# A change to a kernel

A Trainium2 kernel in Tile. Each change is traced through the code before it is run; then its result is given, and at the end why.

## The inputs

From the reference program:

~~~python
D_MODEL = 1024
BATCH = 1
SEQ = 1024
DEPTH = 1
DEC_BATCH = 1
DEC_SEQ = 32
PAST_LEN = 512
CHUNK = 64
D_MIX = D_MODEL
D_CONV = D_MIX // 2
D_RET = D_MIX - D_CONV
N_RET_HEADS = 4
HEAD_DIM = D_RET // N_RET_HEADS
CONV_WIDTH = 31
D_FF = 2816
ROPE_THETA = 10000.0
EPS = 1e-6
D_IN = 2 * D_CONV + 4 * D_RET
kernel_name = "hybrid_conformer_retention_stream_step"
_first_inputs = setup_inputs
_narrow_inputs = setup_inputs
~~~

The reference program's inputs, by name, type and shape:

~~~text
x_prompt: float32 [1, 1024, 1024]
x_sample: float32 [1, 32, 1024]
state_conv: float32 [1, 1, 30, 512]
state_ret: float32 [1, 1, 4, 128, 128]
ffn1_norm_pre: float32 [1, 1024]
ffn1_w_gate: float32 [1, 1024, 2816]
ffn1_w_up: float32 [1, 1024, 2816]
ffn1_w_down: float32 [1, 2816, 1024]
ffn1_norm_post: float32 [1, 1024]
mix_norm_pre: float32 [1, 1024]
w_in: float32 [1, 1024, 3072]
conv_w: float32 [1, 31, 512]
conv_b: float32 [1, 512]
conv_ln_g: float32 [1, 512]
conv_ln_b: float32 [1, 512]
ret_gn_g: float32 [1, 512]
w_out: float32 [1, 1024, 1024]
mix_norm_post: float32 [1, 1024]
ffn2_norm_pre: float32 [1, 1024]
ffn2_w_gate: float32 [1, 1024, 2816]
ffn2_w_up: float32 [1, 1024, 2816]
ffn2_w_down: float32 [1, 2816, 1024]
ffn2_norm_post: float32 [1, 1024]
~~~

## The kernel

This version passes the check below. Parts that the changes do not touch are left out, as marked.

~~~python
import heapq
from contextlib import ExitStack
import numpy as np
import concourse.bass as bass
import concourse.tile as tile
from concourse import mybir
from concourse._compat import with_exitstack
F32 = mybir.dt.float32
F32R = mybir.dt.float32r
AF = mybir.ActivationFunctionType
ALU = mybir.AluOpType
P = 128
D = 1024
KD = D // P
FF = 2816
NF = FF // P
NP = NF // 2
TS = 32
TP = 1024
T = TS + TP
PAST = 512
Q = 264
HT = 2 * Q
GAP = 30
NCV = 4
CW = 31
H = 4
EPS = 1e-6
GAMMA = [1.0 - 2.0 ** (-5 - h) for h in range(H)]
NG, GW = 6, 88
RCH = [[(0, TS), (32, 124), (156, 124), (280, 124), (404, 124)],
       [(0, 106), (106, 106), (212, 106), (318, 105), (423, 105)]]
DBLK = [(0, 1), (1, 2), (3, 2), (5, 2), (7, 4)]
VEC = {}
_o = 0
for _n, _w in (("f1pre", 8), ("f1post", 8), ("mpre", 8), ("mpost", 8), ("f2pre", 8), ("f2post", 8),
               ("cw", NCV * CW), ("cb", NCV), ("lg", NCV), ("lb", NCV), ("gn", H), ("zc", H), ("ex", H)):
    VEC[_n] = _o
    _o += _w
NVEC = _o
WBUFS = 7
FBUFS = 4
TAP_STEP = 1.0
RET_DELAY = (6.0, 11.0, 4.0, 5.0)
SPREAD = 5.0
NORM_DELAY = (2.0, 3.0)
BEGIN_DELAY = 14.0
SPILL_STEP = (1.4, 2.8, 5.6, 9.0)
POST_STEP = 3.0
MAKE_STEP = (4.5, 9.0)
KEEP_DELAY = 5.0
NEXT_DELAY = (16.0, 3.0)
MM_US = 0.124
@with_exitstack
def layer_kernel(ctx: ExitStack, tc: tile.TileContext, a: dict, o: dict):
    nc = tc.nc
    PS = bass.MemoryType.PSUM
    cst = ctx.enter_context(tc.tile_pool(name="cst", bufs=1))
    tp = ctx.enter_context(tc.tile_pool(name="tp", bufs=8))
    wp = ctx.enter_context(tc.tile_pool(name="wp", bufs=WBUFS))
    fp = ctx.enter_context(tc.tile_pool(name="fp", bufs=FBUFS))
    sml = ctx.enter_context(tc.tile_pool(name="sml", bufs=2))
    psm = ctx.enter_context(tc.tile_pool(name="psm", bufs=1, space=PS))
    pss = ctx.enter_context(tc.tile_pool(name="pss", bufs=2, space=PS))
    drm = ctx.enter_context(tc.tile_pool(name="drm", bufs=1, space=bass.MemoryType.DRAM))
    vec = cst.tile([P, NVEC], F32, name="vec")
    idn = cst.tile([P, P], F32, name="idn")
    one = cst.tile([P, P], F32, name="one")
    msk = cst.tile([P, P], F32, name="msk")
    mhalf = cst.tile([P, 8], F32, name="mhalf")
    uid = [0]
    def nm(s):
        uid[0] += 1
        return f"{s}_{uid[0]}"
    now = [0.0]
    pend = []
    def at(t, fn):
        uid[0] += 1
        heapq.heappush(pend, (t, uid[0], fn))
    def later(dt, fn):
        at(now[0] + dt, fn)
    def advance(dt):
        now[0] += dt
        while pend and pend[0][0] <= now[0]:
            heapq.heappop(pend)[2]()
    def held(ins):
        if last_mm:
            tc.add_manual_dep(ins.ins, last_mm[0], mybir.DependencyInfo(
                mybir.DependencyClass.NoSync, mybir.DependencyReason.SCHED_ONLY), reason="load")
    def load(out, in_):
        held(nc.sync.dma_start(out=out, in_=in_))
    last_mm = []
    def step():
        t, _, fn = heapq.heappop(pend)
        now[0] = max(now[0], t)
        fn()
    def flush():
        while pend:
            step()
    def col(name, i):
        return vec[:, VEC[name] + i:VEC[name] + i + 1]
    def ftile(s):
        return fp.tile([P, 8, Q], F32, name=nm(s), tag="f")
    def gtile(s):
        return fp.tile([P, 8, Q], F32, name=nm(s), tag="g", bufs=2)
    def flat(x):
        return x.rearrange("p s c -> p (s c)")
    def stt(n, s, tag="st"):
        return pss.tile([P, 512], F32, name=nm(s), tag=tag)[:, :n]
    def split(x, n, dve):
        hi = wp.tile([P, 4 * P], F32R, name=nm("whi"), tag="wh")[:, :n]
        lo = wp.tile([P, 4 * P], F32R, name=nm("wlo"), tag="wl")[:, :n]
        nc.scalar.activation(hi, x[:, :n], AF.Copy)
        (nc.vector if dve else nc.gpsimd).tensor_tensor(lo, x[:, :n], hi, ALU.subtract)
        return hi, lo
    def raw():
        return wp.tile([P, 4 * P], F32, name=nm("raw"), tag="raw", bufs=5)
    def fetch(t, src, i, nk):
        nc.sync.dma_start(out=t.rearrange("p (k c) -> p k c", k=nk), in_=src[:, i])
    def prep(src, nk, kind, dve_lo, late):
        ws = []
        def seven():
            n = nk * P
            w, keep = src if isinstance(src, tuple) else (src, None)
            a11, a12, a21, a22, s2 = (raw()[:, :n] for _ in range(5))
            for t, i in ((a11, 0), (a21, 1), (a22, 2), (a12, 3)):
                fetch(t, w, i, nk)
            yield
            s1 = wp.tile([P, 4 * P], F32, name=nm("s1"), tag="s1", bufs=1)[:, :n]
            v = nc.vector
            v.tensor_tensor(s1, a21, a22, ALU.add)
            v.tensor_tensor(s2, s1, a11, ALU.subtract)
            v.tensor_tensor(a21, a11, a21, ALU.subtract)
            yield
            for p, x in enumerate((a11, s1, a12, s2, a12, a22, a21)):
                if p == 4:
                    v.tensor_tensor(a12, a12, s2, ALU.subtract)
                if keep and p in (0, 2, 5):
                    pair = []
                    for from_, t in zip(keep, ("wh", "wl")):
                        y = wp.tile([P, 4 * P], F32R, name=nm("w" + t), tag=t)
# ... lines 142 to 147 left out
        def packed():
# ... lines 149 to 156 left out
            v.tensor_tensor(s1, s3, a22, ALU.add)
            v.tensor_tensor(s2, s1, a11, ALU.subtract)
            v.tensor_tensor(s4, a12, s2, ALU.subtract)
            v.tensor_tensor(s3, a11, s3, ALU.subtract)
            yield
            for p, x in enumerate(r):
                m = min(per, 7 - p * per) * n
                hi, lo = split(x, m, p in dve_lo)
                ws.extend((hi[:, o:o + n], lo[:, o:o + n]) for o in range(0, m, n))
                yield
        def plain():
            n = nk * P
            w, kept = src if isinstance(src, tuple) else (src, ())
            t = []
            def get():
                t.append(raw()[:, :n])
                fetch(t[-1], w, (0, 3, 1, 2)[len(t) - 1], nk)
# ... lines 174 to 177 left out
            for p in range(4):
# ... lines 179 to 182 left out
                for to, x in zip(kept, pair):
                    later(KEEP_DELAY, lambda to=to, x=x, p=p: nc.sync.dma_start(out=to[:, p], in_=x.bitcast(F32)))
                yield
        def ready_made():
            for p in range(4):
                tags = ("wh", "wl") if p < 3 else ("raw", "raw")
                pair = []
                for x, t in zip(src, tags):
                    w = wp.tile([P, 4 * P], F32R, name=nm("w" + t), tag=t, **({"bufs": 5} if t == "raw" else {}))
                    load(w.bitcast(F32), x[:, p])
                    pair.append(w)
                ws.append(tuple(pair))
            yield
        return ws, {"seven": seven, "packed": packed, "plain": plain, "made": ready_made}[kind]()
    made_w, to_make = {}, []
    def kept(name):
        made_w[name] = tuple(drm.tile([P, 4, 4 * P], F32, name=nm("wm")) for _ in range(2))
        return made_w[name]
    def make_later(name, src):
        hi, lo = kept(name)
        to_make.extend((src, hi, lo, q) for q in (0, 1))
    def unit_once(name, src, visit):
        if name in made_w:
            unit(made_w[name], 4, [visit], kind="made")
        else:
            unit((src, kept(name)), 4, [visit], kind="plain")
    def make_weights(dt):
        if to_make:
            later(dt, lambda x=to_make.pop(0): make_pair(*x))
    def make_pair(src, hi, lo, q):
        n = 4 * P
        g = flat(fp.tile([P, 8, Q], F32R, name=nm("mk"), tag="g", bufs=2))
# ... lines 215 to 217 left out
        def split2():
            nc.scalar.activation(h, x.bitcast(F32), AF.Copy)
            nc.gpsimd.tensor_tensor(x, x.bitcast(F32), h, ALU.subtract)
        def store():
            for to, v in ((hi, h), (lo, x)):
                nc.sync.dma_start(out=to[:, 2 * q:2 * q + 2], in_=v.bitcast(F32).rearrange("p (a c) -> p a c", a=2))
        later(MAKE_STEP[0], split2)
        later(MAKE_STEP[1], store)
    PART = ((0, 0), (1, 0), (0, 1), (1, 1), (0, 2), (1, 3), (1, 2))
    def differences(b, d):
        v = nc.vector
        v.tensor_tensor(d[:, 0], b[:, 3], b[:, 0], ALU.subtract)
        v.tensor_tensor(d[:, 1], b[:, 2], d[:, 0], ALU.subtract)
        v.tensor_tensor(d[:, 2], b[:, 2], b[:, 3], ALU.subtract)
        v.tensor_tensor(d[:, 3], b[:, 1], d[:, 1], ALU.subtract)
    def ttiles():
        return [tp.tile([P, n, Q], F32R, name=nm(t), tag=t) for t, n in (("tah", 3), ("tal", 3), ("tbh", 4), ("tbl", 4))]
    def seven(t):
        return [(t[2 * a][:, i], t[2 * a + 1][:, i]) for a, i in PART]
    def tbuild(b, d, dst, j, kp):
        t = ttiles()
        nc.scalar.activation(t[0], b[:, 0:3], AF.Copy)
        nc.vector.tensor_tensor(t[1], b[:, 0:3], t[0], ALU.subtract)
        def rest():
            differences(b, d)
            nc.scalar.activation(t[2], d, AF.Copy)
            nc.vector.tensor_tensor(t[3], d, t[2], ALU.subtract)
            dst[j][kp] = seven(t)
        return t, rest
    def tplain(b, dst, j, kp):
        hi = tp.tile([P, 4, Q], F32R, name=nm("tbh"), tag="tbh")
        lo = tp.tile([P, 4, Q], F32R, name=nm("tbl"), tag="tbl")
        nc.scalar.activation(hi, b, AF.Copy)
        nc.vector.tensor_tensor(lo, b, hi, ALU.subtract)
        dst[j][kp] = four(hi, lo)
    def four(hi, lo):
        return [(hi[:, i], lo[:, i]) for i in (0, 3, 1, 2)]
    def pieces(f):
        return f[:, 0:4:3], f[:, 1:3]
    def bank(s, bufs):
        return psm.tile([P, 512], F32, name=nm(s), tag=s, bufs=bufs)[:, :Q]
    def ready(tj, nk):
        while len(tj) < nk or None in [tj.get(k) for k in range(nk)]:
            step()
    def visit_plain(ws, tj, nk, evict, after, between, early=False):
        blocks = [(m, s) for m in (0, 1) for s in (0, 1)]
        def part(m, s, k, ps):
            w = slice(k * P, (k + 1) * P)
            for i in (0, 1):
                (wh, wl), (xh, xl) = ws[2 * m + i], tj[k][2 * i + s]
                for n, (l, r) in enumerate(((wh, xh), (wh, xl), (wl, xh))):
                    mm = nc.tensor.matmul(ps, l[:, w], r, start=k == 0 and i == 0 and n == 0,
                                          stop=k == nk - 1 and i == 1 and n == 2)
            last_mm[:] = [mm.ins.name]
            advance(6 * MM_US)
        def out(m, s):
            return bank(*(("px", 2) if s == 0 else ("py", 1) if m else ("pz", 1)))
        if early:
            ps = {}
            for k in range(nk):
                while k not in tj:
                    step()
                for b in blocks:
                    if k == 0:
                        ps[b] = out(*b)
                    part(*b, k, ps[b])
                between()
            for b in blocks:
                evict(*b, ps[b])
        else:
            ready(tj, nk)
            for b in blocks:
                ps = out(*b)
                for k in range(nk):
                    part(*b, k, ps)
                between()
                evict(*b, ps)
        after()
    def visit(ws, tj, nk, dst, acc, after, between):
        ready(tj, nk)
        def first(to, ps):
            if acc:
                nc.vector.tensor_tensor(to, to, ps, ALU.add)
            else:
                nc.scalar.activation(to, ps, AF.Copy)
        def add(to, ps):
            nc.vector.tensor_tensor(to, to, ps, ALU.add)
        def product(p, ps, start):
            for k in range(nk):
                w = slice(k * P, (k + 1) * P)
                (wh, wl), (xh, xl) = ws[p], tj[k][p]
                for i, (l, r) in enumerate(((wh, xh), (wh, xl), (wl, xh))):
                    mm = nc.tensor.matmul(ps, l[:, w], r, start=start and k == 0 and i == 0,
                                          stop=k == nk - 1 and i == 2, skip_group_check=True)
                last_mm[:] = [mm.ins.name]
                advance(3 * MM_US)
            between()
# ... lines 315 to 322 left out
        add(dst[0], y)
        product(3, x, False)
        first(dst[1], x)
        product(4, z, False)
        add(dst[1], z)
        y = bank("py", 1)
        product(5, y, True)
        first(dst[2], y)
        product(6, x, False)
        add(dst[3], x)
        add(dst[2], x)
        after()
    program = []
    def unit(src, nk, visits, dve_lo=(), kind="seven"):
        program.append((src, nk, visits, dve_lo, kind))
    trickle = []
    def run(opening):
        made = [prep(s, nk, kind, dl, n > 0 and program[n - 1][4] == "made") for n, (s, nk, _, dl, kind) in enumerate(program)]
        made.append(([], iter(())))
        next(made[0][1])
# ... lines 343 to 346 left out
        for n, (src, nk, visits, _, kind) in enumerate(program):
# ... lines 348 to 361 left out
            def between():
                i = count[0]
                count[0] += 1
                for _ in range(plan.count(i)):
                    next(nxt, None)
                while trickle and trickle[0][0] <= now[0]:
                    trickle.pop(0)[1]()
            for before, tj, dst, acc, after in visits:
                if before:
                    before()
                if kind in ("plain", "made"):
                    visit_plain(ws, tj, nk, dst, after, between, acc)
                else:
                    visit(ws, tj, nk, dst(), acc, after, between)
            for _ in nxt:
                pass
# ... lines 378 to 380 left out
    class Norm:
        def __init__(self, n, hold=False):
            self.n, self.got, self.hold = n, 0, hold
        def add(self, x, dt=0.0, sq=None):
            def first(sq=sq):
                if sq is None:
                    sq = fp.tile([P, 4, Q], F32, name=nm("sq"), tag="sq", bufs=1)
                nc.scalar.activation(sq, x, AF.Square)
                a, b = sq[:, 0:4:2], sq[:, 1:4:2]
                if self.got:
                    nc.vector.tensor_tensor(self.ss, self.ss, a, ALU.add)
                    nc.vector.tensor_tensor(self.ss, self.ss, b, ALU.add)
                else:
                    self.ss = fp.tile([P, 2, Q], F32, name=nm("ss"), tag="ss", bufs=2)
                    nc.vector.tensor_tensor(self.ss, a, b, ALU.add)
                self.got += 1
            if dt:
                later(dt, first)
            else:
                first()
        def finish(self, inv, mul, done, dt=NORM_DELAY):
            def first():
                assert self.got == self.n
                sp = stt(8, "sp")
                for g in range(NG):
                    s, c = divmod(g * GW, Q)
                    mm = nc.tensor.matmul(sp[:GW, g:g + 1], self.ss[:, s, c:c + GW], one[:, 0:1], start=True, stop=True)
                    if self.hold:
                        held(mm)
                v = sml.tile([P, 8], F32, name=nm("v"), tag="v")[:GW, :NG]
                r = sml.tile([P, 8], F32, name=nm("r"), tag="r")
                nc.vector.tensor_scalar(v, sp[:GW, :NG], inv / mul ** 2, EPS / mul ** 2, ALU.mult, ALU.add)
                nc.gpsimd.tensor_tensor(r[:GW, :NG], v, mhalf[:GW, :NG], ALU.pow)
                def second():
                    rb = self.ss
                    for s in range(2):
                        bc = stt(Q, "bc", "op")
                        for c in range(Q // GW):
                            g = s * (Q // GW) + c
                            nc.tensor.matmul(bc[:, c * GW:(c + 1) * GW], r[:GW, g:g + 1].to_broadcast([GW, P]), idn[:GW, :GW],
                                             start=True, stop=True)
                        nc.scalar.activation(rb[:, s], bc, AF.Copy)
                    done(rb)
                later(dt[1], second)
            later(dt[0], first)
    def half(j):
        return slice(j * HT, (j + 1) * HT)
    def two(x):
        return x.rearrange("p (s c) -> p s c", s=2)
    def groups(fs):
        return [f[:, 4 * i:4 * i + 4] for f in fs for i in (0, 1)]
    def pre_norm(j, bs, nrm, g, dst, also=None, plain=False, dt=NORM_DELAY, then=lambda: None, slow=False, keep=None):
        def done(rb):
            if keep is not None:
                keep["rb"] = rb
                later(0.1, lambda: go(rb))
            else:
                go(rb)
        def go(rb):
            if also is not None:
                ex = [tp.tile([P, 4, Q], F32R, name=nm("ex"), tag=t) for t in ("tbh", "tbl")]
            rest = []
            def scaled(kp, b):
                for i, x in enumerate(pieces(b)):
                    nc.vector.scalar_tensor_tensor(x, x, col(g, 2 * kp + i), rb, ALU.mult, ALU.mult)
                if plain:
                    tplain(b, dst, j, kp)
            for kp, b in enumerate(bs):
                if slow:
                    later(SPREAD * kp, lambda kp=kp, b=b: scaled(kp, b))
                    continue
                scaled(kp, b)
                if plain:
                    continue
                if kp % 2 == 0:
                    d = gtile("df")
                t, r = tbuild(b, d[:, 4 * (kp % 2):4 * (kp % 2) + 4], dst, j, kp)
                if also is not None:
                    hi, lo = (x[:, kp] for x in ex)
                    nc.scalar.activation(hi, b[:, 3], AF.Copy)
                    nc.vector.tensor_tensor(lo, b[:, 3], hi, ALU.subtract)
                    r11, r21, r22 = ((t[0][:, i], t[1][:, i]) for i in range(3))
                    also[j][kp] = [r11, (hi, lo), r21, r22]
                    rest.append(r)
                else:
                    r()
            for i, r in enumerate(rest):
                if keep is not None:
                    later(11.0 + 3.0 * i, r)
                else:
                    r()
            then()
        nrm.finish(1.0 / D, 1.0, done, dt)
    def residual(j, res):
        xs = []
        for k in range(KD):
            t = "tah" if k % 2 else "tal"
            xs.append(tp.tile([P, 3, Q], F32, name=nm("xs"), tag=t)[:, 0:2])
            load(flat(xs[k]), res[k, :, half(j)])
        return xs
    def post_norm(j, fs, nrm, xs, g, mul, out, gpre, dst, also=None, plain=False, slow=False):
        def done(rb):
            n2 = Norm(4)
            def pair(kp, b):
                for k, y in zip((2 * kp, 2 * kp + 1), pieces(b)):
                    nc.vector.scalar_tensor_tensor(y, y, col(g, k), rb, ALU.mult, ALU.mult)
                    nc.vector.tensor_tensor(y, y, xs[k], ALU.add)
                    nc.sync.dma_start(out=two(out[k, :, half(j)]), in_=y)
                if gpre is not None:
                    n2.add(b, 1.5 if slow else 2.5)
            for kp, b in enumerate(groups(fs)):
                if slow or gpre is not None:
                    later((SPREAD if slow else 2.5) * kp, lambda kp=kp, b=b: pair(kp, b))
                else:
                    pair(kp, b)
            if gpre is not None:
                pre_norm(j, groups(fs), n2, gpre, dst, also if j == 0 else None, plain,
                         (4 * SPREAD, 4.0) if slow else NEXT_DELAY, slow=slow)
        nrm.finish(1.0 / D, mul, done, (4.0, 4.0) if slow else NORM_DELAY)
    def ffn(xt, wgu, wdn, res, gpost, out, gpre, nxt, lead, first, key):
        hth = drm.tile([NP, 2, P, 7, Q], F32, name=nm("hth"))
        htl = drm.tile([NP, 2, P, 7, Q], F32, name=nm("htl"))
        hb = {}
        def up_unit(fp_, j):
            def gate_dst():
                f = hb[fp_, j] = ftile("h")
                return [f[:, i] for i in (0, 3, 1, 2)]
            def gate_after():
                f = hb[fp_, j]
                nc.scalar.activation(f[:, 0:4], f[:, 0:4], AF.Silu)
            def up_dst():
                f = hb[fp_, j]
                return [f[:, i] for i in (4, 7, 5, 6)]
            def up_after():
                f = hb[fp_, j]
                nc.vector.tensor_tensor(f[:, 0:4], f[:, 0:4], f[:, 4:8], ALU.mult)
                spill()
            def spill():
                f = hb.pop((fp_, j))
                raw4 = fp_ >= DBLK[-1][0]
                hi = fp.tile([P, 8, Q], F32R, name=nm("hh"), tag="g", bufs=2)
                lo = fp.tile([P, 8, Q], F32R, name=nm("hl"), tag="g", bufs=2)
                def part(a, b, o):
                    nc.scalar.activation(hi[:, a:b], f[:, a + o:b + o], AF.Copy)
                    nc.vector.tensor_tensor(lo[:, a:b], f[:, a + o:b + o], hi[:, a:b], ALU.subtract)
                def store():
                    n = 4 if raw4 else 7
                    nc.sync.dma_start(out=hth[fp_, j, :, :n], in_=hi[:, :n].bitcast(F32))
                    nc.sync.dma_start(out=htl[fp_, j, :, :n], in_=lo[:, :n].bitcast(F32))
                if raw4:
                    later(SPILL_STEP[0], lambda: part(0, 4, 0))
                    later(SPILL_STEP[2], store)
                    return
                later(SPILL_STEP[0], lambda: part(0, 3, 0))
                later(SPILL_STEP[1], lambda: differences(f[:, 0:4], f[:, 4:8]))
                later(SPILL_STEP[2], lambda: part(3, 7, 1))
                later(SPILL_STEP[3], store)
            def place(m, s):
                return hb[fp_, j][:, ((0, 3), (1, 2))[m][s]]
            def gate_before():
                hb[fp_, j] = ftile("h")
            raw_x = key == 1 and fp_ == 0
            def gate_evict(m, s, ps):
                if raw_x:
                    while "rb" not in un:
                        step()
                    nc.vector.tensor_tensor(place(m, s), ps, un["rb"][:, s], ALU.mult)
                    ps = place(m, s)
                nc.scalar.activation(place(m, s), ps, AF.Silu)
            def up_evict(m, s, ps):
                if raw_x:
                    nc.vector.tensor_tensor(place(m, s), place(m, s), un["rb"][:, s], ALU.mult)
                nc.vector.tensor_tensor(place(m, s), place(m, s), ps, ALU.mult)
            if j == 0 and fp_ < lead:
                x = un if raw_x else first[j]
                return (gate_before, x, gate_evict, fp_ == 0, lambda: None), (None, x, up_evict, False, spill)
            return (None, xt[j], gate_dst, False, gate_after), (None, xt[j], up_dst, False, up_after)
        for j in (0, 1):
            for f in range(lead):
                for i in (0, 1):
                    if j == 0:
                        unit_once((key, f, i), wgu[f, i], up_unit(f, j)[i])
                    else:
                        unit((wgu[f, i], made_w[key, f, i]), 4, [up_unit(f, j)[i]], (4,))
        for f in range(lead, NP):
            vs = [up_unit(f, j) for j in (0, 1)]
            for i in (0, 1):
                v0, v1 = vs[0][i], vs[1][i]
                if f == NP - 1 and i == 1:
                    v1 = (lambda: build(0, 2, 8.0, 0.0), *v1[1:])
                unit(wgu[f, i], 4, [v0, v1])
        ys = [[], []]
        sums = [None, None]
        xs = [None, None]
        def alloc():
            for j in (0, 1):
                ys[j] += [ftile("ys"), ftile("ys")]
        hts = [[{}, {}] for _ in DBLK]
        def load_t(b, j, k):
            kp = DBLK[b][0] + k
            if b == len(DBLK) - 1:
                t = [tp.tile([P, 4, Q], F32R, name=nm(x), tag=x) for x in ("tbh", "tbl")]
                hts[b][j][k] = four(*t)
                parts = [(t[0], hth, slice(0, 4)), (t[1], htl, slice(0, 4))]
            else:
                t = ttiles()
                hts[b][j][k] = seven(t)
                parts = list(zip(t, (hth, htl, hth, htl), (slice(0, 3), slice(0, 3), slice(3, 7), slice(3, 7))))
            return [lambda x=x, n=n, src=src: load(x.bitcast(F32), src[kp, j, :, n]) for x, src, n in parts]
        def build(b, free, us, wait):
            nk = DBLK[b][1]
# ... lines 592 to 597 left out
                    def one(q=q, j=j, k=k):
                        if q == 0:
                            got[b, j, k] = load_t(b, j, k)
                        got[b, j, k][q]()
                    trickle.append((t + (us / n / parts * q if i < n else 0.0), one))
        got = {}
        for b, (k0, nk) in enumerate(DBLK):
            last = b == len(DBLK) - 1
            def dn_visit(m, j, before, b=b, last=last):
                def block(i, s):
                    return ys[j][m // 2][:, 4 * (m % 2) + ((0, 3), (1, 2))[i][s]]
                def dst():
                    return [block(i, s) for i in (0, 1) for s in (0, 1)]
                def evict(i, s, ps):
                    nc.vector.tensor_tensor(block(i, s), block(i, s), ps, ALU.add)
                def after():
                    if last:
                        if m == 0:
                            sums[j] = Norm(4)
                            xs[j] = residual(j, res)
                        sums[j].add(ys[j][m // 2][:, 4 * (m % 2):4 * (m % 2) + 4])
                        if m == 3:
                            post_norm(j, ys[j], sums[j], xs[j], gpost, 0.5, out, gpre, nxt, None, True, j == 1 and gpre is not None)
                return (before, hts[b][j], evict if last else dst, not last and b > 0, after)
            def start(b=b, nk=nk):
                if b == 0:
                    alloc()
                if b + 1 < len(DBLK):
                    us = 21 * nk * MM_US
                    build(b + 1, 8 - 2 * nk, max(5 * us, 16.0), 7 * us)
            def make_first():
                for i in range(len(to_make) if key == 1 else 0):
                    make_weights(1.0 + 7.5 * i)
            src = [wdn[m, :, :, k0:k0 + nk] for m in range(4)]
            if last:
# ... lines 633 to 638 left out
    def mixer(xt, wt):
        cd = drm.tile([NCV, P, T], F32, name="cd")
        rd = drm.tile([H, P, T], F32, name="rd")
        sd = drm.tile([H, P, P], F32, name="sd")
# ... lines 643 to 645 left out
        S = {}
        turn = {}
        def conv_unit(i, j):
            nu = HT + (CW - 1) * (2 - j)
            def before():
                f = cf[i, j] = ftile("cu")
                u = flat(f)[:, U0:U0 + nu]
                if j == 0:
                    load(u[:, 0:CW - 1], a["sconv"][:, i, :])
                    held(nc.gpsimd.memset(u[:, CW - 1 + TS:2 * (CW - 1) + TS], 0.0))
                else:
                    nc.gpsimd.tensor_copy(u[:, 0:CW - 1], cf[i])
            def evict(m, s, ps):
                f = cf[i, j]
                u = flat(f)[:, U0:U0 + nu]
                if m == 0:
                    nc.scalar.activation(f[:, s], ps, AF.Sigmoid)
                else:
                    o0 = (CW - 1) * (2 - j) + s * Q
                    c0 = TS if j == s == 0 else 0
                    nc.vector.tensor_tensor(u[:, o0 + c0:o0 + Q], f[:, s, c0:], ps[:, c0:], ALU.mult)
                    if c0:
                        nc.vector.tensor_tensor(u[:, CW - 1:CW - 1 + TS], f[:, s, :TS], ps[:, :TS], ALU.mult)
            def after():
# ... lines 670 to 672 left out
                if j == 0:
                    nc.sync.dma_start(out=o["convs"][:, i, :], in_=u[:, TS:TS + CW - 1])
                    tl = sml.tile([P, CW - 1], F32, name=nm("tl"), tag=f"tl{i}", bufs=1)
# ... lines 676 to 708 left out
        def go_on(j):
            if ("x", j) not in done:
                return
            if all(("c", i, j) in done for i in range(NCV)) and ("cn", j) not in done:
                done.add(("cn", j))
                jobs.append(lambda: conv_norm(j))
            if all(("r", h, j) in done for h in range(H)) and ("rb", j) not in done:
                done.add(("rb", j))
                jobs.append(lambda: ret_build(j))
            next_job()
        jobs, busy = [], []
        def next_job():
            if jobs and not busy:
                busy.append(1)
                later(0.5, jobs.pop(0))
        def job_done():
            busy.clear()
            next_job()
        def conv_norm(j):
# ... lines 728 to 732 left out
            s = fp.tile([P, 2, Q], F32, name=nm("cs"), tag="ss", bufs=2)
            for i in range(1, NCV):
                nc.vector.tensor_tensor(s, s if i > 1 else cs[0], cs[i], ALU.add)
            def mean():
                for b in range(2):
                    mb = stt(Q, "mb", "op")
                    nc.tensor.matmul(mb, one, s[:, b], start=True, stop=True)
                    for i in range(NCV):
                        nc.vector.scalar_tensor_tensor(cs[i][:, b], mb, -1.0 / (NCV * P), cs[i][:, b], ALU.mult, ALU.add)
                n2 = Norm(2)
                n2.add(bs[0], 3.0)
                n2.add(bs[1], 4.5)
                n2.finish(1.0 / (NCV * P), 1.0, scale, (7.0, 3.0))
            def scale(rb):
                for i in range(NCV):
                    nc.vector.tensor_tensor(cs[i], cs[i], rb, ALU.mult)
                    nc.scalar.activation(cs[i], cs[i], AF.Silu, scale=col("lg", i), bias=col("lb", i))
                    if i % 2:
                        tplain(bs[i // 2], wt, j, i // 2)
                job_done()
            later(5.0, mean)
        def ret_build(j):
            f = gtile("rf")
            for h in range(H):
                load(pieces(f[:, 4 * (h // 2):4 * (h // 2) + 4])[h % 2], two(rd[h, :, half(j)]))
            for i in (0, 1):
                tplain(f[:, 4 * i:4 * i + 4], wt, j, 2 + i)
            job_done()
        def head_unit(h, j):
            def qk_before():
                hf[h, j] = ftile("hd")
                if h == 0:
                    for x, t in (("cos", "tah"), ("sin", "tal")):
                        hf[x] = tp.tile([P, 3, Q], F32, name=nm(x), tag=t)[:, 0:2]
                        load(hf[x], two(a[x][:, half(j)]))
                hf["sw"] = [tp.tile([P, 3, Q], F32, name=nm("sw"), tag=t)[:, 0:2] for t in ("tah", "tal")]
            def qk_evict(m, s, ps):
                sw = hf["sw"][m][:, s]
                nc.scalar.activation(sw[0:64], ps[64:128], AF.Copy)
                nc.scalar.activation(sw[64:128], ps[0:64], AF.Copy)
                nc.vector.tensor_tensor(hf[h, j][:, 2 * m + s], ps, hf["cos"][:, s], ALU.mult)
            def qk_after():
                f = hf[h, j]
                for m, sw in enumerate(hf["sw"]):
                    t = f[:, 2 * m:2 * m + 2]
                    nc.vector.tensor_tensor(sw, sw, hf["sin"], ALU.mult)
                    nc.vector.tensor_tensor(t, t, sw, ALU.add)
            def vg_evict(m, s, ps):
                nc.scalar.activation(hf[h, j][:, 4 + 2 * m + s], ps, AF.Silu if m else AF.Copy)
            def vg_after():
                f = hf[h, j]
                t = {x: flat(f[:, 2 * i:2 * i + 2]) for i, x in enumerate("qkvg")}
                for c, (r0, L) in enumerate(RCH[j]):
                    retain(h, j, c, r0, L, t)
            return (qk_before, xt[j], qk_evict, False, qk_after), (None, xt[j], vg_evict, False, vg_after)
        def retain(h, j, c, r0, L, t):
            smp = j == 0 and c == 0
            rt = RET_DELAY
            q, k, v = (t[x][:, r0:r0 + L] for x in "qkv")
            def first():
                kvs = stt(3 * P, "kvs")
                kp, vp, sp = kvs[:, 0:P], kvs[:, P:2 * P], kvs[:, 2 * P:2 * P + L]
                nc.tensor.transpose(kp[:L], k, idn)
                nc.tensor.transpose(vp[:L], v, idn)
                nc.tensor.matmul(sp[:L], k, q, start=True, stop=True)
                kt = sml.tile([P, P], F32, name=nm("kt"), tag="kt")
                nc.scalar.activation(kt[:L], kp[:L], AF.Copy, scale=float(GAMMA[h] ** L))
                vt = sml.tile([P, P], F32, name=nm("vt"), tag="vt")
                nc.scalar.activation(vt[:L], vp[:L], AF.Copy, scale=vec[:L, VEC["zc"] + h:VEC["zc"] + h + 1])
                sm = sml.tile([P, P], F32, name=nm("sm"), tag="sm")
                nc.vector.tensor_tensor(sm[:L, :L], sp[:L], msk[:L, :L], ALU.mult)
                later(rt[0], lambda: second(kt, vt, sm))
            def second(kt, vt, sm):
                if smp:
                    R = sml.tile([P, P], F32, name=nm("st0"), tag="S", bufs=3)
                    load(R, a["sret"][:, h, :])
                elif j == 1 and c == 0:
                    R = sml.tile([P, P], F32, name=nm("st1"), tag="S", bufs=3)
                    load(R, sd[h])
                else:
                    R = S.get(h)
                uo = stt(2 * P, "uo", "op")
                up, op = uo[:, 0:P], uo[:, P:2 * P]
                nc.tensor.matmul(up, kt[:L], vt[:L], start=True, stop=True)
                nc.tensor.matmul(op[:L], sm[:L, :L], vt[:L], start=True, stop=R is None)
                if R is not None:
                    nc.tensor.matmul(op[:L], q, R, start=False, stop=True)
                Sn = sml.tile([P, P], F32, name=nm("S"), tag="S", bufs=3)
                if R is None:
                    nc.scalar.activation(Sn, up, AF.Copy)
                else:
                    nc.vector.scalar_tensor_tensor(Sn, R, float(GAMMA[h] ** L), up, ALU.mult, ALU.add)
                if smp:
                    nc.sync.dma_start(out=o["rets"][:, h, :], in_=Sn)
# ... lines 827 to 830 left out
                bs = sml.tile([P, 6], F32, name=nm("bs"), tag="bs")
                mv = sml.tile([P, 2], F32, name=nm("mv"), tag="mv")
                nc.vector.bn_stats(bs[:L], op[:L])
                nc.vector.bn_aggr(mv[:L], bs[:L])
                rs = sml.tile([P, 2], F32, name=nm("rs"), tag="rs")
                nc.vector.tensor_scalar(rs[:L, 0:1], mv[:L, 1:2], vec[:L, VEC["ex"] + h:VEC["ex"] + h + 1], None, ALU.add)
                nc.gpsimd.tensor_tensor(rs[:L, 1:2], rs[:L, 0:1], mhalf[:L, 0:1], ALU.pow)
                on = sml.tile([P, P], F32, name=nm("on"), tag="on")
                nc.vector.tensor_scalar(on[:L], op[:L], mv[:L, 0:1], rs[:L, 1:2], ALU.subtract, ALU.mult)
                later(rt[1], lambda: third(on))
            def third(on):
                rp = stt(L, "rp")
                nc.tensor.transpose(rp, on[:L], idn[:L, :L])
                r = t["g"][:, r0:r0 + L]
                nc.vector.scalar_tensor_tensor(r, rp, col("gn", h), r, ALU.mult, ALU.mult)
                if c == len(RCH[j]) - 1:
                    nc.sync.dma_start(out=rd[h, :, half(j)], in_=t["g"])
                    hf.pop((h, j))
                    done.add(("r", h, j))
                    go_on(j)
            at = max(now[0] + rt[2], turn.get(h, 0.0))
            turn[h] = at + rt[3]
            later(at - now[0], first)
        def free(j):
            done.add(("x", j))
            go_on(j)
        return conv_unit, head_unit, free
    def out_proj(wt, res, gpost, out, gpre, nxt, also):
        ys = [[], []]
        sums = [None, None]
        xs = []
        def o_visit(m, j):
            def before():
                if m % 2 == 0:
                    ys[j].append(ftile("ys"))
                if m == j == 0:
                    to_make.extend(to_make2)
                    for i in range(len(to_make)):
                        make_weights(20.0 + 7.0 * i)
            def evict(i, s, ps):
                nc.scalar.activation(ys[j][m // 2][:, 4 * (m % 2) + ((0, 3), (1, 2))[i][s]], ps, AF.Copy)
            def after():
                if m == 0:
                    sums[j] = Norm(4)
                    if j == 0:
                        xs[:] = [residual(0, res), residual(1, res)]
                sums[j].add(ys[j][m // 2][:, 4 * (m % 2):4 * (m % 2) + 4])
                if m == 3:
                    post_norm(j, ys[j], sums[j], xs[j], gpost, 1.0, out, gpre, nxt, also)
            return (before, wt[j], evict, False, after)
        for j in (0, 1):
            for m in range(4):
                unit_once(("wo", m), a["wo"][m], o_visit(m, j))
    x1 = drm.tile([KD, P, T], F32, name="x1")
    x2 = drm.tile([KD, P, T], F32, name="x2")
    xt = [[{}, {}] for _ in range(4)]
    nc.sync.dma_start(out=vec, in_=a["vec"])
    nc.vector.memset(one, 1.0)
    nc.vector.memset(mhalf, -0.5)
    first = [[{}, {}], [{}, {}]]
    un = {}
    def fetch_x(j, q):
        f = ftile("x")
        for k in range(4):
            to = pieces(f[:, 4 * (k // 2):4 * (k // 2) + 4])[k % 2]
            nc.sync.dma_start(out=to, in_=two(a["x"][4 * q + k, :, half(j)]))
        return f
    inp = [None, None]
    def opening():
        inp[0] = [fetch_x(0, q) for q in (0, 1)]
        nc.sync.dma_start(out=idn, in_=a["idn"])
        at(0.0, lambda: begin(0))
        at(0.0, others)
    def others():
        inp[1] = [fetch_x(1, q) for q in (0, 1)]
        nc.sync.dma_start(out=msk, in_=a["msk"])
    def begin(j):
# ... lines 908 to 911 left out
        for i, b in enumerate(bs):
            if j == 0:
                hi = tp.tile([P, 4, Q], F32R, name=nm("uh"), tag="tbh")
                lo = tp.tile([P, 4, Q], F32R, name=nm("ul"), tag="tbl")
                for n, (x, h, l) in enumerate(zip(pieces(b), pieces(hi), pieces(lo))):
                    g = col("f1pre", 2 * i + n)
                    nc.scalar.activation(h, x, AF.Copy, scale=g)
                    nc.vector.scalar_tensor_tensor(l, x, g, h, ALU.mult, ALU.subtract)
                un[i] = four(hi, lo)
            nrm.add(b, 0.0 if j == 0 else 2.0 * i, sq[i // 2][:, 4 * (i % 2):4 * (i % 2) + 4] if j == 0 else None)
        pre_norm(j, bs, nrm, "f1pre", xt[0], first[0] if j == 0 else None, False, (9.5, 2.0) if j == 0 else (12.0, 4.0),
                 (lambda: later(BEGIN_DELAY, lambda: begin(1))) if j == 0 else lambda: None, keep=un if j == 0 else None)
    win = a["win"]
    for x in "h0 c0 c1 h1".split():
# ... lines 926 to 935 left out
    def cu(i, j):
        unit_once(("win", i), win[i], conv(i, j))
    def hu(h, j):
        for i, v in enumerate(head(h, j)):
            unit_once(("win", 4 + 2 * h + i), win[4 + 2 * h + i], v)
    for j in (0, 1):
        for x in ("h0", "c0", "c1", "h1", "c2", "h2", "c3", "h3") if j == 0 else ("c0", "c1", "h0", "c2", "h1", "c3", "h2", "h3"):
            (cu if x[0] == "c" else hu)(int(x[1]), j)
        src, nk, ((b, tj, dst, acc, after),), dl, pl = program[-1]
        def then(after=after, j=j):
            after()
            free(j)
        program[-1] = (src, nk, [(b, tj, dst, acc, then)], dl, pl)
# ... lines 949 to 952 left out
def constants():
# ... lines 954 to 963 left out
    ex = EPS * g[None, :] ** (-2.0 * (i[:, None] + 1.0))
    f = lambda v: np.ascontiguousarray(v, dtype=np.float32)
    return dict(
        cos=f(np.concatenate([cos, cos])), sin=f(np.concatenate([-sin, sin])),
        msk=f(msk), idn=f(np.eye(P)),
    ), f(np.concatenate([zc, ex], axis=1))
def kernel(**inputs):
# ... lines 971 to 973 left out
    def blocks(m, pairs):
        t = m.reshape(m.shape[0] // P, P, m.shape[1] // P, P)
        return np.ascontiguousarray(np.stack([
            np.stack([t[0::2, :, c1], t[0::2, :, c2], t[1::2, :, c2], t[1::2, :, c1]], axis=0).transpose(2, 0, 1, 3)
            for c1, c2 in pairs]))
    def cols(v):
        return v.reshape(-1, P).T
    arrays, tails = constants()
    x = np.concatenate([w["x_sample"][0], w["x_prompt"][0]], axis=0)
    arrays["x"] = np.ascontiguousarray(x.T).reshape(KD, P, T)
    even = lambda n: [(2 * i, 2 * i + 1) for i in range(n // 2)]
    for i in ("1", "2"):
        arrays["wgu" + i] = np.stack([blocks(w[f"ffn{i}_w_gate"][0], even(NF)), blocks(w[f"ffn{i}_w_up"][0], even(NF))], axis=1)
# ... lines 987 to 991 left out
    arrays["vec"] = np.ascontiguousarray(np.concatenate(
        [cols(w[n][0]) for n in ("ffn1_norm_pre", "ffn1_norm_post", "mix_norm_pre", "mix_norm_post", "ffn2_norm_pre", "ffn2_norm_post")]
        + [w["conv_w"][0].T.reshape(NCV, P, CW).transpose(1, 0, 2).reshape(P, NCV * CW)]
        + [cols(w[n][0]) for n in ("conv_b", "conv_ln_g", "conv_ln_b", "ret_gn_g")] + [tails], axis=1))
    nc = bacc.Bacc("TRN2", target_bir_lowering=False, num_devices=1, dynamic_dma_scratch_size=1024)
    ins = {k: nc.dram_tensor("in_" + k, v.shape, mybir.dt.from_np(v.dtype), kind="ExternalInput").ap() for k, v in arrays.items()}
    shapes = {"y": (KD, P, T), "convp": (P, NCV, CW - 1), "convs": (P, NCV, CW - 1), "retp": (P, H, P), "rets": (P, H, P)}
    outs = {k: nc.dram_tensor("out_" + k, s, F32, kind="ExternalOutput").ap() for k, s in shapes.items()}
# ... lines 1000 to 1008 left out
~~~

## The check

Each version is built for the chip and then run in the instruction-level simulator with its race detector on. The run must end, and the outputs must be finite and agree with the reference within bounds. A version can fail by a data race, a semaphore race, a deadlock, NaN or inf, wrong values, a read of memory that it has not written, or a refusal by the build. The simulator fills memory that was never written with NaN and refuses most reads of bytes that still belong to an earlier tile. Tile gives a tile its slot at its first write; tiles of one tag take their slots in the order in which the code first writes them, while other ready work may be reordered; a deadlock over slots is found when the kernel is built.

## Change 1, to the kernel above

~~~diff
--- before.py
+++ after.py
@@ -40,7 +40,7 @@
 NVEC = _o
 WBUFS = 7
 FBUFS = 4
-TAP_STEP = 1.0
+TAP_STEP = 0.87
 RET_DELAY = (6.0, 11.0, 4.0, 5.0)
 SPREAD = 5.0
 NORM_DELAY = (2.0, 3.0)
@@ -83,9 +83,9 @@
         now[0] += dt
         while pend and pend[0][0] <= now[0]:
             heapq.heappop(pend)[2]()
-    def held(ins):
-        if last_mm:
-            tc.add_manual_dep(ins.ins, last_mm[0], mybir.DependencyInfo(
+    def held(ins, after=None):
+        if after or last_mm:
+            tc.add_manual_dep(ins.ins, after or last_mm[0], mybir.DependencyInfo(
                 mybir.DependencyClass.NoSync, mybir.DependencyReason.SCHED_ONLY), reason="load")
     def load(out, in_):
         held(nc.sync.dma_start(out=out, in_=in_))
@@ -261,24 +261,25 @@
             step()
     def visit_plain(ws, tj, nk, evict, after, between, early=False):
         blocks = [(m, s) for m in (0, 1) for s in (0, 1)]
+        ks = (2, 3, 0, 1) if early == 2 else range(nk)
         def part(m, s, k, ps):
             w = slice(k * P, (k + 1) * P)
             for i in (0, 1):
                 (wh, wl), (xh, xl) = ws[2 * m + i], tj[k][2 * i + s]
                 for n, (l, r) in enumerate(((wh, xh), (wh, xl), (wl, xh))):
-                    mm = nc.tensor.matmul(ps, l[:, w], r, start=k == 0 and i == 0 and n == 0,
-                                          stop=k == nk - 1 and i == 1 and n == 2)
+                    mm = nc.tensor.matmul(ps, l[:, w], r, start=k == ks[0] and i == 0 and n == 0,
+                                          stop=k == ks[-1] and i == 1 and n == 2)
             last_mm[:] = [mm.ins.name]
             advance(6 * MM_US)
         def out(m, s):
             return bank(*(("px", 2) if s == 0 else ("py", 1) if m else ("pz", 1)))
         if early:
             ps = {}
-            for k in range(nk):
+            for k in ks:
                 while k not in tj:
                     step()
                 for b in blocks:
-                    if k == 0:
+                    if k == ks[0]:
                         ps[b] = out(*b)
                     part(*b, k, ps[b])
                 between()
@@ -288,7 +289,7 @@
             ready(tj, nk)
             for b in blocks:
                 ps = out(*b)
-                for k in range(nk):
+                for k in ks:
                     part(*b, k, ps)
                 between()
                 evict(*b, ps)
@@ -442,7 +443,9 @@
             rest = []
             def scaled(kp, b):
                 for i, x in enumerate(pieces(b)):
-                    nc.vector.scalar_tensor_tensor(x, x, col(g, 2 * kp + i), rb, ALU.mult, ALU.mult)
+                    ins = nc.vector.scalar_tensor_tensor(x, x, col(g, 2 * kp + i), rb, ALU.mult, ALU.mult)
+                    if keep is not None:
+                        held(ins, keep["evicted"])
                 if plain:
                     tplain(b, dst, j, kp)
             for kp, b in enumerate(bs):
@@ -503,6 +506,9 @@
         hb = {}
         def up_unit(fp_, j):
             def gate_dst():
+                if key == 1 and fp_ >= NP - 3 and j == 0:
+                    for dt in (9.0, 12.0):
+                        make_weights(dt)
                 f = hb[fp_, j] = ftile("h")
                 return [f[:, i] for i in (0, 3, 1, 2)]
             def gate_after():
@@ -544,7 +550,7 @@
                 if raw_x:
                     while "rb" not in un:
                         step()
-                    nc.vector.tensor_tensor(place(m, s), ps, un["rb"][:, s], ALU.mult)
+                    un["evicted"] = nc.vector.tensor_tensor(place(m, s), ps, un["rb"][:, s], ALU.mult).ins.name
                     ps = place(m, s)
                 nc.scalar.activation(place(m, s), ps, AF.Silu)
             def up_evict(m, s, ps):
@@ -877,7 +883,7 @@
                 sums[j].add(ys[j][m // 2][:, 4 * (m % 2):4 * (m % 2) + 4])
                 if m == 3:
                     post_norm(j, ys[j], sums[j], xs[j], gpost, 1.0, out, gpre, nxt, also)
-            return (before, wt[j], evict, False, after)
+            return (before, wt[j], evict, 2 * (m == 0 and j == 1), after)
         for j in (0, 1):
             for m in range(4):
                 unit_once(("wo", m), a["wo"][m], o_visit(m, j))
~~~

### Trace

1. The diff, in order.
 - `TAP_STEP` 1.0 to 0.87: emission times of the conv taps.
 - `held(ins, after=None)`: the dependency's source may now be named.
 - `visit_plain`: `ks` is (2,3,0,1) when `early == 2`; it sets k order and start/stop flags on banks px, py, pz.
 - `scaled`: each in-place scaling is held behind `keep["evicted"]`, a new key of `un`.
 - `gate_dst`: up to six extra `make_weights` calls (tag g, DRAM tiles from `kept`).
 - `gate_evict`: stores the instruction name in `un["evicted"]`.
 - `o_visit`: fourth field becomes `2 * (m == 0 and j == 1)`.

2. `TAP_STEP`. The tap body is left out. The printed change only moves callback times. Thirty-one steps shrink from 31 to about 27 time units. Data dependencies are derived by Tile, so no shown access loses its order.

3. `held`. With `after` absent, `after or last_mm[0]` reduces to the old expression. With `last_mm` empty and `after` None, nothing is added. The dependency is NoSync, used here from one Vector instruction to another. The returned object has `.ins`, as `held(nc.gpsimd.memset(...))` and `mm.ins.name` already use it.

4. Accumulation flags. For `early` False, 0 or True, `early == 2` is false, so `ks = range(nk)`, `ks[0]` is 0 and `ks[-1]` is `nk-1`: the old flags. For the output projection's m=0, j=1, nk is 4. First trip k=2, i=0, n=0 has start; k=3 and k=0 have none; the last, k=1, i=1, n=2, has stop. Weights and moving operands are both indexed by the same k, so the sum has the same 24 products per block.

5. Are four groups open at once safe? Blocks (0,0) and (1,0) take the two px buffers, (0,1) takes pz, (1,1) takes py. `bank` allocates a full [P,512] F32 tile, 2 KiB, so each group has its own bank. The Trainium skill's PSUM page says a first matmul clears the bits of its whole bank in the written quadrants; no other open group is in that bank. Side work uses `pss` tags, which are other tiles. The flags therefore accumulate correctly.

6. Can the early wait fail? `while k not in tj: step()` waits for `wt[1][2]`, which `ret_build` writes through `tplain(..., 2 + i)`; keys 0 and 1 come from `conv_norm`. `next_job` runs either job first. If `conv_norm` is first, the loop steps through both and k=0,1 follow without waiting. If `ret_build` is first, k=2,3 are issued while the norm is pending. The latter then uses op and st banks and needs none of px, py, pz. Of the `wt[1]` tiles, the k=2,3 matmuls need only the retention tiles, so a load held behind them does not close a cycle. The heap still has the same producers as under `ready`, and the `ys` tile is first written by `evict`, after all k, as before.

7. Slots around it. `post_norm(0)` is pending during this visit and builds more tbh/tbl tiles. Its path takes 2+3, then up to 7.5 and 2.5, with `NEXT_DELAY` 16+3 beginning at its `done`: about 24 units from the end of j=0, m=3. `conv_norm` after its start takes 5+7+3. The new advance before k=0 is at most 2·4·0.744 = 5.95. `conv_norm`'s opening, lines 728 to 732, is left out, and so is its start time. On the printed lines tbh has eight slots: four for `wt[0]`, already consumed by the j=0 visits, and four for `wt[1]`, so the late norm has a place before the new tiles. No inversion is shown.

8. `keep["evicted"]`: is it always set before `go` runs? `done` sets `un["rb"]` and schedules `go` 0.1 later. The gate's evictions follow all sixteen parts of its early visit. `begin(0)` fills every `un[0..3]` in one call at time 0. `finish` schedules `first` at 9.5. Each part advances 6·0.124 = 0.744. After part 13 the clock is 9.672, so `first` runs there and schedules `second` at 11.672. Part 15 is 11.160; part 16 is 11.904, so `second` runs in the last advance and sets `rb`, with `go` due at 12.004. That advance stops with 12.004 pending.

9. Next come `between()`, which has no printed advance, and `evict` for (0,0). There `while "rb" not in un` is already false, and `un["evicted"]` is written. All four evictions are traced before the up visit's first advance pops `go`. So `keep["evicted"]` names the fourth. The margin is thin: a clock 0.572 ahead of `begin` would move `first` to part 12, `second` to part 15 and `go` to part 16, a KeyError. Parts of `run` are left out, so whether anything moves the clock between cannot be read; the printed path moves it by none.

10. Does this dependency form a cycle? The eviction needs PSUM from `un`'s hi/lo tiles and `rb`. The scaling writes x, which those matmuls do not read. The eviction is earlier on the same Vector queue and does not need the scaling. `un` now carries string keys beside 0..3; `ready` checks `tj.get(k)` for k in 0..3 only, and the up visit already met "rb" there.

11. Extra `make_weights`. `raw_x` shows key 1 is the first FFN. Pairs fp_ 8, 9, 10 at j=0 give six calls; each is guarded by `if to_make`. `make_first` counts `len(to_make)` later, so nothing is made twice. The DRAM tiles are written earlier than before, and readers come later in the program.

12. Tag g, two slots. From fp_ 7 on `raw4` holds, so the preceding j=1 spill writes hi/lo at 1.4 and stores at 5.6. The new makes start at 9 and 12, split 4.5 later and store at 18 and 21. This FFN's next spill begins after gate j0, gate j1 and up j0, 3·10.4 = 31.2, plus 1.4. Each make needs one g tile as printed (lines 215 to 217 are left out), so two fit between spills with no reversal. A spill's store and a make need no data from each other.

13. The sq and ss tags: the early visit shifts side work by a few units. `conv_norm`'s sums and `post_norm`'s rb finish without needing each other's later tiles, since `pair` needs no sq. No cycle results.

14. Weighing: the accumulation order, banks, slots and make schedule close. The riskiest new access is `keep["evicted"]`; it is closed by `later(0.1, lambda: go(rb))` falling at 12.004 against 11.904. The remaining doubt is clock movement in unseen lines and the slot order after the shifted taps. The forecast is a pass.

Verdict before the run: it passes the check (chance of passing: 82 in 100).

### Result

The version deadlocked.

~~~text
DeadlockException: Deadlock detected!
Tile px_135_409 (needed by I-410, InstMatmult from kernel.py::270) is waiting for a slot of tag 'px' of pool 'psm' (bufs=2); all of that tag's slots are held by px_102_233, px_106_258.
Tile pz_165_486 (needed by I-487, InstMatmult from kernel.py::270) is waiting for a slot of tag 'pz' of pool 'psm' (bufs=1); all of that tag's slots are held by pz_105_251.
Tile py_175_552 (needed by I-553, InstMatmult from kernel.py::270) is waiting for a slot of tag 'py' of pool 'psm' (bufs=1); all of that tag's slots are held by py_107_265.
Tile h_89_194 (needed by I-393, InstTensorTensor from kernel.py::553) is waiting for a slot of tag 'f' of pool 'fp' (bufs=4); all of that tag's slots are held by x_103_240, x_104_245, x_65_159, x_66_164.
Tile whi_176_585 (needed by I-587, InstActivation from kernel.py::113) is waiting for a slot of tag 'wh' of pool 'wp' (bufs=7); all of that tag's slots are held by whi_108_272, whi_112_308, whi_116_338, whi_127_389, whi_161_480, whi_166_513, whi_171_546.
Tile raw_220_774 (needed by I-775, InstDMACopy from kernel.py::119) is waiting for a slot of tag 'raw' of pool 'wp' (bufs=5); all of that tag's slots are held by raw_134_407, raw_186_593, raw_187_595, raw_188_597, raw_189_599.
If the tiles on a line above must be live at the same time, raise bufs= for their tag or give some of them another tag.
  line 1006, in kernel: with tile.TileContext(nc, schedule_with_timeline_sim=True) as tc:
~~~

## Trying a fix

Tag f has four slots. The message gives them to x_65, x_66, x_103 and x_104, while the gate's eviction, I-393 at line 553, is the first write of h_89. `fetch_x(0, ...)` and `fetch_x(1, ...)` make two x tiles each, all written earlier in the code. So h_89 needs x_65 or x_66 to be released, hence scaled and read by `tbuild`. The change's `held(ins, keep["evicted"])` puts that scaling behind the fourth eviction: a cycle. The px, pz and py lines wait for evictions; the wh and raw lines likely queue behind them. Step 10 overlooked the destination's slot. While `h_89` shares tag f's four slots with the four x tiles written earlier, the scaling must be free to precede the eviction. A fifth f slot costs 8448 bytes per partition, more than the printed pools leave; postponing `others` would reorder tag f. So the hold goes, with its key.

~~~diff
--- before.py
+++ after.py
@@ -444,7 +444,5 @@
             def scaled(kp, b):
                 for i, x in enumerate(pieces(b)):
-                    ins = nc.vector.scalar_tensor_tensor(x, x, col(g, 2 * kp + i), rb, ALU.mult, ALU.mult)
-                    if keep is not None:
-                        held(ins, keep["evicted"])
+                    nc.vector.scalar_tensor_tensor(x, x, col(g, 2 * kp + i), rb, ALU.mult, ALU.mult)
                 if plain:
                     tplain(b, dst, j, kp)
@@ -551,5 +549,5 @@
                     while "rb" not in un:
                         step()
-                    un["evicted"] = nc.vector.tensor_tensor(place(m, s), ps, un["rb"][:, s], ALU.mult).ins.name
+                    nc.vector.tensor_tensor(place(m, s), ps, un["rb"][:, s], ALU.mult)
                     ps = place(m, s)
                 nc.scalar.activation(place(m, s), ps, AF.Silu)
~~~

The scaling and its `tbuild` reads no longer wait for an eviction, so x_65 can be released and h_89 can take its slot, as in the passing kernel. The key lookup disappears too. The patch adds no tile and no dependency. What remains untested is what the deadlock hid: the order (2, 3, 0, 1) in the output projection, the six earlier `make_weights` calls on tag g, and the shorter tap step. Their printed slots and banks close; left-out lines keep some doubt. Chance of passing: 80 in 100.

The patched version passed the check.

The run confirms that the deadlock is gone, and the check found no second fault behind it; the patched version was not run on a chip. The patch cures the fault and gives up one part of the change, the scaling's hold; `after=None` in `held` stays unused. No run tested a fifth slot or a later `others`.

## Why change 1 failed

A tile takes its slot at its first write, by the check's text, and keeps it while users are still to come, by the message's "held by" list. When no slot of the tag is free, an instruction that makes a first write therefore waits for the last users of an older tile of the tag, whatever data it reads. The hold names the fourth eviction, which writes the same tile, `h_89`, as I-393, so it cannot go ahead before that tile has its slot. Before the change no edge ran from the evictions to the scaling, so the x tiles could finish first.

On a chip. The build stops while the instructions are being ordered, so no program exists and nothing reaches a chip.

The trace in hindsight. Step 10 went wrong: "The eviction is earlier on the same Vector queue and does not need the scaling." It tested data operands and queue order, and did not ask where the eviction's output tile gets its slot. Step 12 counted tag g and step 7 counted `tbh`, but no step counted tag f, although `gate_before` prints `ftile("h")`.

The printed code would have shown it: `FBUFS = 4`, two `ftile("x")` in each of `inp[0]` and `inp[1]`, and `others` due at 0.0, so it runs by the first part's advance, long before the evictions after part sixteen.

Step 14 says that the slots close, which does not hold for tag f, and it ranked the KeyError timing as riskiest. The arithmetic of steps 8 and 9 (9.672, 11.904, 12.004) recounts correctly, but it shows only that the key is set in time; it does not count the slots of tag f. Step 13's "No cycle results" looked only at sq and ss. The patched version keeps the early visit and the extra makes, and passes with them.

To carry over. When a change orders any use of an old tile behind an instruction, check whether that instruction, or one that it waits for, uses a tile of the same tag that has no slot yet, and count that tag's live tiles at that point.
